# A change to a kernel

A Trainium2 kernel in raw Bass. Each change is traced through the code before it is run; then its result is given, and at the end why.

## The inputs

From the reference program:

~~~python
D_MODEL = 1024
BATCH = 1
SEQ = 1024
DEPTH = 2
N_A_LAYERS = (DEPTH + 1) // 2
N_B_LAYERS = DEPTH // 2
DEEPNORM_ALPHA = (2.0 * DEPTH) ** 0.25
DEEPNORM_BETA = (8.0 * DEPTH) ** -0.25
LN_EPS = 1e-5
RMS_EPS = 1e-5
GLA_HEADS = 4
GLA_DK_TOTAL = D_MODEL // 2
GLA_DV_TOTAL = D_MODEL
GLA_DK = GLA_DK_TOTAL // GLA_HEADS
GLA_DV = GLA_DV_TOTAL // GLA_HEADS
GLA_GATE_RANK = 16
GLA_GATE_TAU = 16.0
GLA_CHUNK = 64
GLA_IN = 2 * GLA_DK_TOTAL + 2 * GLA_DV_TOTAL + GLA_GATE_RANK
SWA_GROUPS = ((128, 1), (512, 4), (2048, 16))
SWA_N_GROUPS = len(SWA_GROUPS)
SWA_HEAD_DIM = 128
SWA_Q_HEADS = 8
SWA_KV_HEADS = 2
SWA_REP = SWA_Q_HEADS // SWA_KV_HEADS
SWA_OUT = SWA_Q_HEADS * SWA_HEAD_DIM
SWA_Q_TOTAL = SWA_N_GROUPS * SWA_OUT
SWA_IN = SWA_Q_TOTAL + SWA_OUT
SWA_KV_HALF = SWA_N_GROUPS * SWA_KV_HEADS * SWA_HEAD_DIM
SWA_KV_TOTAL = 2 * SWA_KV_HALF
SWA_BLOCK = 128
ROPE_THETA = 10000.0
N_MIXERS = 2
RMS_EPS_2 = 1e-6
Q_BLOCK = 128
MAX_POS_OFFSET = 4096
DA_HEADS = 8
def setup_inputs(seed=0):
    out = dict(first_inputs(seed))
    for name, value in second_inputs(seed + 1).items():
        if name != "x":
            out[name + "_2"] = value
    return out
def setup_inputs(seed=0):
    import zlib
    import numpy as np
    out = dict(_drawn_inputs(seed))
    spreads = {}
    factors = {'gla_w_a2': 2.706,
     'gla_b_a2': 6.492,
     'gla_norm_g': 8.0,
     'norm_g0_2': 6.451,
     'lam_q1_2': 7.681,
     'lam_k1_2': 5.957,
     'lam_q2_2': 5.891,
     'lam_k2_2': 8.0,
     'subln_g_2': 6.041,
     'ada_b1_2': 5.0,
     'norm_g1_2': 8.0,
     'q_a_norm_g_2': 8.0,
     'kv_a_norm_g_2': 8.0,
     'final_norm_g_2': 2.965}
    for name, (base, spread) in spreads.items():
        noise = np.random.default_rng([zlib.crc32(name.encode()), seed]).standard_normal(out[name].shape)
        drawn = base * np.exp(spread * noise) if base else spread * noise
        out[name] = __import__('jax').numpy.asarray(drawn.astype(out[name].dtype))
    for name, factor in factors.items():
        out[name] = (out[name] * factor).astype(out[name].dtype)
    return out
~~~

## The kernel

This version passes the check below. Parts that the changes do not touch are left out, as marked.

~~~python
import math
from collections import namedtuple
from contextlib import ExitStack
import numpy as np
import concourse.bass as bass
from concourse import mybir
F32 = mybir.dt.float32
F32R = mybir.dt.float32r
I32 = mybir.dt.int32
ALU = mybir.AluOpType
ACT = mybir.ActivationFunctionType
AX = mybir.AxisListType
P = 128
S = 1024
D = 1024
KT = D // P
NT = S // P
# ... lines 18 to 25 left out
SWA_HEADS, SWA_KV, SWA_GROUPS = 8, 2, ((128, 1), (512, 4), (2048, 16))
DA_HEADS, DA_QK = 8, 64
MLA_HEADS, MLA_Q_LORA, MLA_KV_LORA, MLA_NOPE, MLA_ROPE = 8, 384, 256, 128, 64
LAMBDA_INIT = 0.8 - 0.6 * math.exp(-0.3 * 0)
SLOTS = dict(gate=2, gla=6 * GLA_HEADS, out0=8, swa=SWA_KV * (6 + 16), out1=8, da=4 * DA_HEADS, out2=8,
             mla_in=6 + 8, mla=2 + 8, out3=8)
FIRST, _n = {}, 0
for _name, _count in SLOTS.items():
    FIRST[_name] = _n
    _n += _count
N_SLOTS = _n
# ... lines 37 to 46 left out
        self.x_t, self.w_slots, self.vecs_in, self.ident_in, self.c_in, self.ada_t = (
            d[n] for n in ("x_t", "w_slots", "vecs_in", "ident_in", "c_in", "ada_t"))
# ... lines 49 to 55 left out
def weight_stream(nc, g, block, name, per=2):
    lo, hi = FIRST[name] + 4, min(FIRST[name] + SLOTS[name] + 4, N_SLOTS)
    n_pairs = (hi - lo) // 2
    def loads(sp):
        if n_pairs <= 0:
            return
        with sp.Fori(0, n_pairs) as i:
            for u in range(2):
                sp.wait_ge(g.raw_free, i * 2 + (lo + u - 1))
                sp.dma_start(g.w_raw[:, u, :], g.w_slots[bass.ds(i * 2 + (lo + u), 1), :, :]
                             .rearrange("o p n -> (o p) n")).then_inc(g.raw_full[u], 16)
# ... lines 67 to 69 left out
def pool_product(nc, out, in0, in1, op):
    for c in column_parts(4):
        last = nc.gpsimd.tensor_tensor(out[:, c], in0[:, c], in1[:, c], op)
    return last
def pool_high(nc, out, raw):
    for c in column_parts(2):
        nc.gpsimd.tensor_scalar(out[:, c], raw[:, c], 1.0, 0.0, ALU.mult, ALU.add)
def split_slot(nc, pool, g, base, off):
    u = base % 2
    pool.wait_ge(g.raw_full[u], off * 8 + 16 * (base // 2 + 1))
    pool.wait_ge(g.slot_done, off + (base - 1))
    pool.sem_inc(g.split_begun, 1)
    pool_high(nc, g.w_hi[:, u, :], g.w_raw[:, u, :])
    pool.drain()
    pool_product(nc, g.w_lo[:, u, :], g.w_raw[:, u, :], g.w_hi[:, u, :], ALU.subtract)\
        .then_inc(g.w_ready, 1)
    pool.drain()
    pool.sem_inc(g.raw_free, 1)
def split_slots(nc, pool, g, name):
    lo, hi = FIRST[name] + 2, min(FIRST[name] + SLOTS[name] + 2, N_SLOTS)
# ... lines 90 to 93 left out
def project_half(nc, g, dst, u, half, x_hi, x_lo, k_tiles=range(KT), first_block=0, signal=None, weights=None):
    n = len(k_tiles)
    both_hi, both_lo = weights or (g.w_hi, g.w_lo)
    for j, k in enumerate(k_tiles):
        w_hi = both_hi[:, u, (first_block + j) * P:(first_block + j + 1) * P]
        w_lo = both_lo[:, u, (first_block + j) * P:(first_block + j + 1) * P]
# ... lines 100 to 113 left out
def gate_phase(nc, g):
    s0 = FIRST["gate"]
    with ExitStack() as ctx:
# ... lines 117 to 122 left out
        def _(sp):
            for i in range(4):
                sp.dma_start(g.o_t[:, 2 * i:2 * i + 2, :], g.x_t[2 * i:2 * i + 2].rearrange("k p s -> p k s"))\
                    .then_inc(x_in[i], 16)
                if i < 2:
                    sp.dma_start(g.w_raw[:, i, :], g.w_slots[i]).then_inc(g.raw_full[i], 16)
            sp.dma_start(g.vecs[:, :], g.vecs_in).then_inc(m.const_in, 16)
            sp.dma_start(g.ident[:, :], g.ident_in).then_inc(m.const_in, 16)
            for u in range(2):
                sp.wait_ge(g.raw_free, u + 1)
                sp.dma_start(g.w_raw[:, u, :], g.w_slots[2 + u]).then_inc(g.raw_full[u], 16)
            sp.wait_ge(g.raw_free, s0 + 3)
            sp.dma_start(g.w_raw[:, 0, :], g.w_slots[s0 + 4]).then_inc(g.raw_full[0], 16)
            sp.wait_ge(m.const_in, 32)
        @block.gpsimd
        def _(pool):
            nc.gpsimd.memset(g.ones[:, :], 1.0).then_inc(m.ones_ready, 1)
            for u in range(2):
                pool.wait_ge(g.raw_full[u], 16)
                pool.sem_inc(g.split_begun, 1)
                pool_high(nc, g.w_hi[:, u, :], g.w_raw[:, u, :])
                pool.drain()
                pool_product(nc, g.w_lo[:, u, :], g.w_raw[:, u, :], g.w_hi[:, u, :], ALU.subtract)\
                    .then_inc(g.w_ready, 1)
                pool.drain()
                pool.sem_inc(g.raw_free, 1)
            split_slot(nc, pool, g, s0 + 2, 0)
        @block.tensor
        def _(pe):
            pe.wait_ge(m.ones_ready, 1)
            keep_busy(nc, g, g.pj[:, 0, :], 40)
            pe.wait_ge(g.w_ready, s0 + 1)
# ... lines 155 to 163 left out
            pe.wait_ge(g.w_ready, s0 + 2)
# ... lines 165 to 179 left out
        def _(dve):
            for k in range(KT):
                dve.wait_ge(m.x_hi_ready, k + 1)
                nc.vector.tensor_tensor(g.x_lo[:, k, :], g.o_t[:, k, :], g.x_hi[:, k, :], ALU.subtract).then_inc(m.x_lo_ready, 1)
            dve.wait_ge(m.a_hi_ready, 1)
            nc.vector.tensor_tensor(a_lo[:, 0, :], g.pj[:, 0, :], a_hi[:, 0, :], ALU.subtract).then_inc(m.a_lo_ready, 1)
# ... lines 186 to 190 left out
def gla_phase(nc, g):
    s0 = FIRST["gla"]
    N_ROWS = 48
    with ExitStack() as ctx:
        sb = lambda n, shape, dt=F32: ctx.enter_context(nc.sbuf_tensor(n, shape, dt))
# ... lines 196 to 229 left out
        def _(sp):
# ... lines 231 to 234 left out
            sp.wait_ge(g.raw_free, s0 + 2)
            sp.dma_start(g.w_raw[:, 1, :], g.w_slots[s0 + 3]).then_inc(g.raw_full[1], 16)
            weight_stream(nc, g, block, "gla")(sp)
        @block.tensor
        def _(pe):
            def start_slot(h, j):
                pe.wait_ge(g.w_ready, h * 6 + (s0 + j + 1))
# ... lines 242 to 257 left out
            def out_products(k):
                if k == 0:
                    pe.wait_ge(g.w_ready, s0 + GLA_HEADS * 6 + 2)
# ... lines 261 to 372 left out
        def _(act):
            act.sem_inc(m.ms_read, 1)
# ... lines 375 to 465 left out
        def _(pool):
            split_slot(nc, pool, g, s0 + 1, 0)
            with pool.Fori(0, GLA_HEADS) as h:
# ... lines 469 to 489 left out
                pool_product(nc, qe[:, :], qe[:, :], q_t[:, :], ALU.mult).then_inc(m.qe_ready, 1)
# ... lines 491 to 495 left out
                pool_product(nc, kd_t[:, :], kd_t[:, :], k_t[:, :], ALU.mult).then_inc(m.kdt_ready, 1)
# ... lines 497 to 499 left out
        def _(dve):
# ... lines 501 to 516 left out
            dve.sem_inc(m.head_end, 1)
# ... lines 518 to 542 left out
            for h in range(GLA_HEADS):
# ... lines 544 to 549 left out
                def sub(n):
# ... lines 551 to 557 left out
                    nc.vector.tensor_tensor(d_[:, :, :w // 2], ref, view[:, :, :w // 2], ALU.subtract).then_inc(m.subs, 1)
# ... lines 559 to 586 left out
                nc.vector.tensor_tensor(kd_t[:, :].rearrange("p (n w) -> p n w", w=CHUNK),
                                        last[:, :, CHUNK - 1:CHUNK].broadcast_to([P, CHUNKS, CHUNK]), last,
                                        ALU.subtract).then_inc(m.kde_ready, 1)
# ... lines 590 to 611 left out
                if h == GLA_HEADS - 1:
                    for k in range(GLA_EARLY):
                        dve.wait_ge(m.o_hi_ready, k + 1)
                        nc.vector.scalar_tensor_tensor(out=g.x_lo[:, k, :], in0=g.o_t[:, k, :], scalar=0.5, in1=g.x_hi[:, k, :],
                                                       op0=ALU.mult, op1=ALU.subtract).then_inc(m.o_lo_ready, 1)
# ... lines 617 to 625 left out
                dve.sem_inc(m.head_end, 1)
# ... lines 627 to 637 left out
def last_weights(g, slot):
    free = [g.x_lo[:, r, :] for r in (4, 5, 6)] + [g.x_hi[:, r, :] for r in range(7)]
    return (g.w_hi[:, slot, :], g.w_lo[:, slot, :]) if slot < 2 else tuple(free[2 * (slot - 2):2 * (slot - 2) + 2])
EARLY = {3: (KT - 1, ((0, 0), (0, 1), (1, 0))), 0: (GLA_EARLY, ((0, 0), (0, 1), (1, 0), (1, 1))), 1: (KT - 1, ((0, 0), (0, 1))), 2: (KT - 1, ((0, 0), (0, 1)))}
def out_phase(nc, g, idx):
    s0 = FIRST[f"out{idx}"]
    center, rms, final = idx < 2, idx > 0, idx == 3
    both = center and rms
    first, begun = EARLY[idx]
    to_split = KT if final else first
    split_of = lambda half, k: half * (KT - first) + k - first + 1
    N_ROWS = 24
    with ExitStack() as ctx:
        sb = lambda n, shape, dt=F32: ctx.enter_context(nc.sbuf_tensor(f"out{idx}_" + n, shape, dt))
        n_own = 1 if final else KT - 2
        own_hi, own_lo = sb("w_hi", [P, n_own, S], F32R), sb("w_lo", [P, n_own, S], F32R)
        if idx == 0:
            g.swa_ahead = (own_hi[:, 3, :], own_hi[:, 4, :])
# ... lines 656 to 658 left out
        acc2 = sb("sum2", [P, 2, HALF]) if center else acc
        sq2 = sb("squares2", [P, 2, HALF]) if both else sq
        names = ("hi_ready split unit_done evac sums_ready sq_ready sq_used "
                 + "acc_ready sum_done var_ready rs_ready scaled " * center + "sq2_ready sq2_used acc3_ready " * both
                 + "ss2_done rs2_ready " * rms + "h_scaled " * (rms and not final) + "h_ready x_out " * final
                 + "x_ready x_out hi2_ready lo2_ready " * (not final) + "tables " * center).split()
        m = semaphores(nc, f"out{idx}_", names)
        res_in = [nc.alloc_semaphore(f"out{idx}_res{i}") for i in range(8)]
        block = ctx.enter_context(nc.Block())
        at, t = g.at, g.o_t
        residual = g.x_t if idx == 0 else g.x_res
        cols = (slice(0, HALF), slice(HALF, S))
        bank = lambda b: at[:, b * HALF:(b + 1) * HALF]
        pj_bank = lambda b: g.pj[:, b // 2, cols[b % 2]] if b < 4 else bank(b - 4)
        operand = lambda k: last_operand(g, k) if final else (g.x_hi[:, k, :], g.x_lo[:, k, :])
        BANK = [4, 5, 0, 1, 2, 3, 0, 1, 6, 2, 3, 0, 1, 2, 3, 0] if final else [0, 1] * KT if (1, 0) in begun else [0, 1, 2, 3] * (KT // 2)
        if (1, 0) in begun and not final:
            BANK[KT:] = (2, 3, 0, 1, 0, 1, 2, 3)
        LAST_IN_BANK = [max((j for j in range(n) if BANK[j] == BANK[n]), default=None) for n in range(2 * KT)]
# ... lines 678 to 684 stand in the diff
        PASS_TWO = {11: (0, 1), 12: (2, 3), 13: (4, 5), 14: (6, 7)}
        @block.sync
        def _(sp):
            def load_residual(half):
                for i in range(4):
                    if 2 * i + 1 >= to_split:
                        sp.wait_ge(m.split, split_of(half, 2 * i + 1))
                    sp.dma_start(t[:, 2 * i:2 * i + 2, cols[half]], residual[2 * i:2 * i + 2, :, cols[half]].rearrange("k p s -> p k s"))\
                        .then_inc(res_in[half * 4 + i], 16)
            def load_weights(lo, hi):
                for slot in range(lo, min(hi, N_SLOTS)):
# ... lines 696 to 702 stand in the diff
            if idx == 0:
                for dst, src in ((g.swa_cos, g.swa_cos_in), (g.swa_sin, g.swa_sin_in), (g.swa_band, g.swa_band_in)):
                    sp.dma_start(dst[:, :], src).then_inc(m.tables, 16)
                for b in range(2):
                    sp.dma_start(tmp[b::2, 0, 0:P], g.swa_blocks_in[b * P // 2:(b + 1) * P // 2, :]).then_inc(m.tables, 16)
            elif idx == 1:
                for dst, n in ((g.cos, 0), (g.sin, 1)):
                    sp.dma_start(dst[:, :], g.rope_d[n]).then_inc(m.tables, 16)
            load_weights(s0 + KT + 2, s0 + KT + 4)
            for half in range(2):
                for i in range(4):
                    if final:
# ... lines 715 to 721 left out
            if center:
                sp.wait_ge(m.tables, 80 if idx == 0 else 32)
        @block.gpsimd
        def _(pool):
            def split(slot, hi, lo):
                u = slot % 2
                pool.wait_ge(g.raw_full[u], 16 * (slot // 2 + 1))
                pool.sem_inc(g.split_begun, 1)
                pool_high(nc, hi, g.w_raw[:, u, :])
                pool.drain()
# ... lines 732 to 738 stand in the diff
                    pool.wait_ge(g.slot_done, s0 + u + 1)
                    split(s0 + KT + u, *w_of(u))
                if both:
                    for l, done in ((2, 4), (3, KT)):
                        pool.wait_ge(g.slot_done, s0 + done)
                        split(s0 + KT + l, *g.da_weights[l])
                if idx == 0:
                    pool.wait_ge(g.slot_done, s0 + KT - 1)
                    split(s0 + KT + 2, *g.swa_ahead)
                elif idx == 2:
                    split(s0 + KT + 2, g.mla_ahead_hi[:, 0, :], g.mla_ahead_lo[:, 0, :])
        @block.tensor
        def _(pe):
            def products(dst, w_hi, w_lo, half, k):
                w = slice(k * P, (k + 1) * P)
                x_hi, x_lo = operand(k)
                nc.tensor.matmul(dst, w_hi[:, w], x_hi[:, cols[half]], start=(k == 0), stop=False)
                nc.tensor.matmul(dst, w_hi[:, w], x_lo[:, cols[half]], start=False, stop=False)
                return nc.tensor.matmul(dst, w_lo[:, w], x_hi[:, cols[half]], start=False, stop=(k == KT - 1))
            def unit(half, slot):
                n = half * KT + slot
                if half == 0:
                    pe.wait_ge(g.w_ready, s0 + slot + 1)
                if LAST_IN_BANK[n] is not None:
                    pe.wait_ge(m.evac, LAST_IN_BANK[n] + 1)
                for k in range(first if (half, slot) in begun else 0, KT):
# ... lines 765 to 768 left out
                    mm = products(pj_bank(BANK[n]), *w_of(slot), half, k)
# ... lines 770 to 772 left out
            def first_sum(half):
                if center:
                    pe.wait_ge(m.acc_ready, half + 1)
                    column_sums(acc[:, half, :], bank(2 * half)).then_inc(m.sum_done, 1)
            def second_sum(half):
                pe.wait_ge(m.sums_ready, half + 1)
                column_sums(acc2[:, half, :], bank(2 * half + 1)).then_inc(m.sum_done if center else m.ss2_done, 1)
            def next_slot(half, ks, us=(0,)):
                for k in ks:
                    pe.wait_ge(m.lo2_ready, half * KT + k + 1)
                    for u in us:
                        if k == 0:
                            if half == 0:
                                pe.wait_ge(g.w_ready, s0 + KT + 1 + u)
                            pe.wait_ge(m.evac, UNITS - 3 + 2 * u + half)
                        mm = products(g.pj[:, u, cols[half]], g.w_hi[:, u, :], g.w_lo[:, u, :], half, k)
# ... lines 789 to 814 left out
            elif final:
# ... lines 816 to 826 left out
        def _(act):
# ... lines 828 to 847 left out
            def pass_one(half, k):
                n, x = half * KT + k, t[:, k, cols[half]]
                act.wait_ge(m.scaled, n + 1)
                nc.scalar.activation(x, x, ACT.Identity, bias=vec(g, f"ln_b{idx}", k)).then_inc(m.x_ready, 1)
# ... lines 852 to 891 left out
        def _(dve):
            for half in range(2):
                for k in range(to_split, KT):
                    dve.wait_ge(m.hi_ready, split_of(half, k))
                    nc.vector.scalar_tensor_tensor(out=g.x_lo[:, k, cols[half]], in0=t[:, k, cols[half]], scalar=0.5,
                                                   in1=g.x_hi[:, k, cols[half]], op0=ALU.mult, op1=ALU.subtract).then_inc(m.split, 1)
            def evacuate(n):
# ... lines 899 to 914 left out
                else:
# ... lines 916 to 918 left out
                    if not final:
                        dve.drain()
                        dve.sem_inc(m.x_ready, 1)
            def add_square(n):
                half, k = divmod(n, KT)
                if k >= 1:
# ... lines 925 to 928 left out
                    if k == KT - 1:
                        dve.drain()
                        dve.sem_inc(m.sums_ready, 1)
            def add_square2(k):
                if k >= 1:
# ... lines 934 to 937 left out
                    if k == KT - 1:
                        dve.drain()
                        dve.sem_inc(m.acc3_ready, 1)
# ... lines 941 to 950 left out
            def low(half, k):
                dve.wait_ge(m.hi2_ready, half * KT + k + 1)
                if rms:
                    shift = (idx - 1) * N_ROWS + k
                    nc.vector.scalar_tensor_tensor(out=g.x_lo[:, k, cols[half]], in0=tmp[:, k % 2, :], scalar=g.mod[:, shift:shift + 1],
                                                   in1=g.x_hi[:, k, cols[half]], op0=ALU.add, op1=ALU.subtract).then_inc(m.lo2_ready, 1)
# ... lines 957 to 987 left out
                        nc.vector.scalar_tensor_tensor(out=x, in0=x, scalar=vec(g, "final", k), in1=r, op0=ALU.mult, op1=ALU.mult)\
# ... lines 989 to 1039 left out
def swa_phase(nc, g):
    s0 = FIRST["swa"]
    HEADS = SWA_HEADS // SWA_KV
# ... lines 1043 to 1049 left out
    with ExitStack() as ctx:
        sb = lambda n, shape, dt=F32: ctx.enter_context(nc.sbuf_tensor(n, shape, dt))
# ... lines 1052 to 1098 left out
        def _(sp):
            def load(slot, u):
                sp.wait_ge(g.raw_free, slot + (s0 + 4 - 1))
                sp.dma_start(g.w_raw[:, u, :], g.w_slots[bass.ds(slot + (s0 + 4), 1), :, :].rearrange("o p n -> (o p) n"))\
                    .then_inc(g.raw_full[u], 16)
# ... lines 1104 to 1168 left out
        def _(pe):
            def piece(slot, u, e, *free, dst=proj, weights=None):
                half, q = divmod(e, 4)
                w_hi, w_lo = weights or (g.w_hi[:, u, :], g.w_lo[:, u, :])
                if q == 0:
                    if half == 0:
                        pe.wait_ge(g.w_ready, slot + (s0 + 1))
# ... lines 1176 to 1192 left out
            def alone(kv):
                pending = None
                before = "k"
                if kv == 0:
                    pe.sem_inc(m.half_done, 2)
# ... lines 1198 to 1215 left out
            def head(kv, hh, h, nxt):
# ... lines 1217 to 1226 left out
                def scores(i):
# ... lines 1228 to 1240 left out
                    mm.then_inc(m.s_done, 1)
# ... lines 1242 to 1247 left out
                def weighted(i):
# ... lines 1249 to 1264 left out
                    mm.then_inc(m.pv_done, 1)
                def out_products(k):
                    if k == 0:
                        pe.wait_ge(g.w_ready, s0 + SLOTS["swa"] + 2)
# ... lines 1269 to 1308 left out
        def _(act):
            act.sem_inc(m.pt_evac, 2)
# ... lines 1311 to 1343 left out
            def head(kv, hh, h, nxt):
# ... lines 1345 to 1370 left out
                def take_p(i):
                    w = len(parts(i))
                    act.wait_ge(m.t_done, h * N + (i + 1))
                    act.wait_ge(m.pv_done, h * N + (i + 1))
# ... lines 1375 to 1408 left out
        def _(dve):
# ... lines 1410 to 1412 left out
            dve.sem_inc(m.sm_done, 2)
            dve.sem_inc(m.o_taken, 1)
            dve.sem_inc(m.pv_done, 2)
# ... lines 1416 to 1431 left out
            def head(kv, hh, h, nxt):
                z = hh * 4 + (kv * PER_KV + 9)
                def turn_q(j, half):
                    if nxt:
                        if half == 0:
                            dve.wait_ge(m.s_done, h * N + LAST_OF[j])
                        cosine(j, z + (1 + j), half)
                def shift(i):
# ... lines 1440 to 1448 left out
                    dve.wait_ge(m.s_done, h * N + (i + 1))
# ... lines 1450 to 1458 left out
                def out_low(lo, hi):
                    for k in range(lo, hi):
                        dve.wait_ge(m.o_hi_ready, k + 1)
                        nc.vector.scalar_tensor_tensor(out=g.x_lo[:, k, :], in0=g.o_t[:, k, :], scalar=0.5, in1=g.x_hi[:, k, :],
                                                       op0=ALU.mult, op1=ALU.subtract).then_inc(m.o_lo_ready, 1)
# ... lines 1464 to 1474 left out
                nc.vector.tensor_tensor(spread(lse[:, :]), spread(lse[:, :]), dense(nm[:, :]), ALU.subtract).then_inc(m.lse_ready, 1)
# ... lines 1476 to 1486 left out
                nc.vector.tensor_tensor(ee[:, 0, :], lse_t[0:NT, :], top[:, :], ALU.subtract)
                nc.vector.tensor_tensor(in_order(ee[:, 1, :], d1), by_token(nat[:, 0, :], d1), in_order(top[:, :], d1), ALU.subtract)
                nc.vector.tensor_tensor(in_order(ee[:, 2, :], d2), by_token(nat[:, 1, :], d2), in_order(top[:, :], d2), ALU.subtract)\
# ... lines 1490 to 1512 left out
                dve.wait_ge(m.pv_done, h * N + (N + 2))
# ... lines 1514 to 1521 left out
def da_phase(nc, g):
    s0 = FIRST["da"]
    SCALE = DA_QK ** -0.5
    L, HEADS = 4, DA_HEADS
    with ExitStack() as ctx:
        sb = lambda n, shape, dt=F32: ctx.enter_context(nc.sbuf_tensor("da_" + n, shape, dt))
        own = (slice(0, DA_QK), slice(DA_QK, P))
        cols = (slice(0, HALF), slice(HALF, S))
        q_hi, q_lo, k_hi, k_lo = [sb(n, [P, 2, S], F32R) for n in ("q_hi_", "q_lo_", "k_hi_", "k_lo_")]
# ... lines 1531 to 1537 left out
        names = ("vec_in dots_ready exp_ready half_done j_act j_dve q_swapped k_swapped turned rope_ready hi_ready "
                 "lo_ready vt_done v_ready th_ready s_done nm_ready exps p_ready t_done t_evac pv_done o_evac sq_ready ss_done "
                 "rs_ready ss_taken final o_hi_ready o_lo_ready").split()
        m = semaphores(nc, "da_", names)
        block = ctx.enter_context(nc.Block())
# ... lines 1543 to 1548 left out
        def heads(engine, head):
            head(0, 0, True, False)
            with engine.Fori(0, (HEADS - 2) // 2) as i:
                head(i * 2 + 1, 1, False, False)
                head(i * 2 + 2, 0, False, False)
            head(HEADS - 1, 1, False, True)
        @block.sync
        def _(sp):
# ... lines 1557 to 1562 left out
            def load(hh, l):
                u = l % 2
                sp.wait_ge(g.raw_free, hh * L + (s0 + 4 + l - 1))
                sp.dma_start(g.w_raw[:, u, :], g.w_slots[bass.ds(hh * L + (s0 + 4 + l), 1), :, :].rearrange("o p n -> (o p) n"))\
                    .then_inc(g.raw_full[u], 16)
            def feed(hh):
                swap(hh, 0)
                load(hh, 0)
                swap(hh, 1)
                for l in range(1, L):
                    load(hh, l)
            for l in range(L):
# ... lines 1575 to 1580 stand in the diff
                pool.wait_ge((m.q_swapped, m.k_swapped)[l], hh * 64 + 64)
                pool_product(nc, swp[:, l, :], swp[:, l, :], g.sin[:, :], ALU.mult)
                pool_product(nc, raw[:, l, :], raw[:, l, :], g.cos[:, :], ALU.mult)
                pool.drain()
                pool_product(nc, raw[:, l, :], raw[:, l, :], swp[:, l, :], ALU.add).then_inc(m.rope_ready, 1)
            def prepare(hh):
                split_slot(nc, pool, g, s0 + 2, hh * L)
                rope(hh, 0)
                split_slot(nc, pool, g, s0 + 3, hh * L)
                rope(hh, 1)
                split_slot(nc, pool, g, s0 + 4, hh * L)
                split_slot(nc, pool, g, s0 + 5, hh * L)
            for l, swapped in enumerate((m.q_swapped, m.k_swapped)):
                pool.wait_ge(swapped, 64)
                pool_product(nc, swp[:, l, :], swp[:, l, :], g.sin[:, :], ALU.mult).then_inc(m.turned, 1)
            split_slot(nc, pool, g, s0 + 4, 0)
# ... lines 1597 to 1602 stand in the diff
                l, half = divmod(e, 2)
                u = l % 2
                if ks[0] == 0:
                    if half == 0:
                        pe.wait_ge(g.w_ready, hh * L + (s0 + l + 1))
                    if l == 0:
                        pe.wait_ge(m.j_dve, hh * 2 + (half + 1))
                    else:
                        pe.wait_ge(m.j_act, hh * 6 + (2 * (l - 1) + half + 1) if taken is None else taken)
                for k in ks:
                    w = slice(k * P, (k + 1) * P)
                    nc.tensor.matmul(proj(half), g.w_hi[:, u, w], g.x_hi[:, k, cols[half]], start=(k == 0), stop=False)
                    nc.tensor.matmul(proj(half), g.w_hi[:, u, w], g.x_lo[:, k, cols[half]], start=False, stop=False)
                    mm = nc.tensor.matmul(proj(half), g.w_lo[:, u, w], g.x_hi[:, k, cols[half]], start=False, stop=(k == KT - 1))
# ... lines 1617 to 1626 left out
            def scores(h, u, n):
# ... lines 1628 to 1631 left out
                for half in range(2):
                    for c in range(2):
                        nc.tensor.matmul(bank(c, half), q_hi[own[c], u, tile], k_hi[own[c], u, cols[half]], start=True, stop=False)
                    for c in range(2):
                        nc.tensor.matmul(bank(c, half), q_lo[own[c], u, tile], k_hi[own[c], u, cols[half]], start=False, stop=False)
                    for c in range(2):
                        mm = nc.tensor.matmul(bank(c, half), q_hi[own[c], u, tile], k_lo[own[c], u, cols[half]], start=False, stop=True)
                mm.then_inc(m.s_done, 1)
# ... lines 1640 to 1646 left out
            def output(h, u, n):
# ... lines 1648 to 1655 left out
                mm.then_inc(m.pv_done, 1)
# ... lines 1657 to 1659 left out
            def out_products(k, slots=(0, 1)):
                if k == 0 and 0 in slots:
                    pe.wait_ge(g.w_ready, s0 + HEADS * L + 2)
                    pe.wait_ge(m.j_dve, HEADS * 2 + 2)
                pe.wait_ge(m.o_lo_ready, k + 1)
                w = slice(k * P, (k + 1) * P)
                for slot in slots:
                    nc.tensor.matmul(proj(slot), g.w_hi[:, slot, w], g.x_hi[:, k, cols[0]], start=(k == 0), stop=False)
                    nc.tensor.matmul(proj(slot), g.w_hi[:, slot, w], g.x_lo[:, k, cols[0]], start=False, stop=False)
                    nc.tensor.matmul(proj(slot), g.w_lo[:, slot, w], g.x_hi[:, k, cols[0]], start=False, stop=False)
# ... lines 1670 to 1704 left out
            def first_piece(l, half):
                w_hi, w_lo = g.da_weights[l]
# ... lines 1707 to 1713 left out
            pe.sem_inc(m.half_done, 2)
            pe.wait_ge(g.w_ready, s0 + 4)
# ... lines 1716 to 1730 left out
        def _(act):
            act.sem_inc(m.t_evac, 1)
            act.sem_inc(m.o_evac, 1)
            act.sem_inc(m.exps, 1)
            act.sem_inc(m.pv_done, 1)
# ... lines 1736 to 1759 left out
            def take_p(h, n, j):
                act.wait_ge(m.t_done, h * (2 * NT) + (2 * n + j + 1))
                if j == 0:
                    act.wait_ge(m.pv_done, h * NT + (n + 1))
# ... lines 1764 to 1769 left out
            def take_o(h, half, first):
                act.wait_ge(m.pv_done, h * NT + (4 * half + 5))
                if not (first and half == 0):
                    act.wait_ge(m.final, h * 2 + half)
# ... lines 1774 to 1780 left out
            def out_high(k):
                act.wait_ge(m.final, 2 * k + 2)
# ... lines 1783 to 1816 left out
            act.sem_inc(m.j_act, 4)
# ... lines 1818 to 1831 left out
        def _(dve):
            dve.sem_inc(m.j_dve, 2)
            dve.sem_inc(m.lo_ready, 2)
# ... lines 1835 to 1849 left out
            def low(hh, u, l):
                dve.wait_ge(m.hi_ready, hh * 2 + (l + 1))
                dst, hi, scale = ((q_lo, q_hi, SCALE), (k_lo, k_hi, 1.0))[l]
# ... lines 1853 to 1858 left out
            def negative_max(h, n, c):
                col = 2 * (n % 2) + c
                if c == 0:
                    dve.wait_ge(m.s_done, h * NT + (n + 1))
# ... lines 1863 to 1873 left out
            def final(h, half):
# ... lines 1875 to 1877 left out
                nc.vector.tensor_tensor(o_half(h, half), o_half(h, half), o[:, :], ALU.mult).then_inc(m.final, 1)
            def out_low(k):
                dve.wait_ge(m.o_hi_ready, k + 1)
                nc.vector.scalar_tensor_tensor(out=g.x_lo[:, k, :], in0=g.o_t[:, k, :], scalar=0.5, in1=g.x_hi[:, k, :],
                                               op0=ALU.mult, op1=ALU.subtract).then_inc(m.o_lo_ready, 1)
# ... lines 1883 to 1917 left out
def mla_in_phase(nc, g):
# ... lines 1919 to 1926 left out
    with ExitStack() as ctx:
        sb = lambda n, shape, dt=F32: ctx.enter_context(nc.sbuf_tensor("mla_" + n, shape, dt))
# ... lines 1929 to 1939 left out
        def _(sp):
            for p in range(4, END + 2):
                sp.wait_ge(g.raw_free, s0 + p - 1)
                sp.dma_start(g.w_raw[:, p % 2, :], g.w_slots[s0 + FROM.get(p, p)]).then_inc(g.raw_full[p % 2], 16)
        @block.gpsimd
        def _(pool):
            def turn_pair(j):
                pool.wait_ge(m.pair_swapped, j + 1)
                pool_product(nc, swp[:, j % 2, :], swp[:, j % 2, :], g.sin[:, :], ALU.mult).then_inc(m.pair_turned, 1)
# ... lines 1949 to 1953 left out
            pool_product(nc, swp[:, 0, :], swp[:, 0, :], g.sin[:, :], ALU.mult).then_inc(m.turned, 1)
# ... lines 1955 to 1961 left out
        def _(pe):
# ... lines 1963 to 1988 left out
            for l in range(2, N_L + 1):
                pe.wait_ge(g.w_ready, s0 + l + 1)
# ... lines 1991 to 1999 left out
            for kind, i in ORDER:
                pe.wait_ge(g.w_ready, s0 + POS[kind, i] + 1)
# ... lines 2002 to 2053 left out
        def _(dve):
            def low(l):
                dve.wait_ge(m.hi_ready, l + 1)
                nc.vector.tensor_tensor(g.lat_lo[:, l, :], raw[:, l, :], g.lat_hi[:, l, :], ALU.subtract).then_inc(m.lat_ready, 1)
# ... lines 2058 to 2070 left out
            dve.sem_inc(m.gate_done, 1)
# ... lines 2072 to 2095 left out
def mla_phase(nc, g):
    s0, o0 = FIRST["mla"], FIRST["out3"]
    SCALE = (MLA_NOPE + MLA_ROPE) ** -0.5
    N_Q, N_KV = MLA_Q_LORA // P, MLA_KV_LORA // P
    PAIRS = MLA_HEADS // 2
    with ExitStack() as ctx:
        sb = lambda n, shape, dt=F32: ctx.enter_context(nc.sbuf_tensor("mla_" + n, shape, dt))
        q_hi, q_lo, k_hi, k_lo = (g.x_hi[:, j, :] for j in range(4))
# ... lines 2104 to 2109 left out
        own = (slice(0, MLA_ROPE), slice(MLA_ROPE, P))
# ... lines 2111 to 2130 left out
        def _(sp):
            weight_stream(nc, g, block, "mla")(sp)
            for slot in (4, 5):
                sp.wait_ge(g.raw_free, o0 + slot - 1)
                sp.dma_start(g.w_raw[:, (o0 + slot) % 2, :], g.w_slots[o0 + slot]).then_inc(g.raw_full[(o0 + slot) % 2], 16)
        @block.gpsimd
        def _(pool):
# ... lines 2138 to 2141 left out
            def split_out(slot):
                u = (o0 + slot) % 2
                hi, lo = last_weights(g, slot)
                pool.wait_ge(g.raw_full[u], 16 * ((o0 + slot) // 2 + 1))
                pool.sem_inc(g.split_begun, 1)
                pool_high(nc, hi, g.w_raw[:, u, :])
                pool.drain()
                pool_product(nc, lo, g.w_raw[:, u, :], hi, ALU.subtract).then_inc(g.w_ready, 1)
                pool.drain()
                pool.sem_inc(g.raw_free, 1)
# ... lines 2152 to 2160 left out
        def _(pe):
# ... lines 2162 to 2171 left out
            def scores(h, n):
# ... lines 2173 to 2186 left out
                mm.then_inc(m.s_done, 1)
            def head(h, last):
# ... lines 2189 to 2205 left out
                def output(half):
# ... lines 2207 to 2212 left out
                    mm.then_inc(m.pv_done, 1)
                def out_products(half, slot, rows):
                    if rows[0] == 0:
                        pe.wait_ge(g.w_ready, o0 + slot + 1)
                        pe.wait_ge(m.exps, h * NT + NT - 1 + half)
                    w_hi, w_lo = last_weights(g, slot)
# ... lines 2219 to 2232 left out
                if not last:
                    pe.wait_ge(g.w_ready, h + (s0 + 4))
# ... lines 2235 to 2257 left out
            pe.wait_ge(g.w_ready, s0 + 3)
# ... lines 2259 to 2266 left out
        def _(act):
            def pair_high(j):
                for c in range(2):
                    hi = nc.scalar.copy(pe_both[own[c], 2 * j + c, :], q_pe[own[c], j, :])
                hi.then_inc(m.pe_hi_ready, 1)
            def take_q(h):
                act.wait_ge(m.proj_done, h * 2 + 1)
                nc.scalar.copy(q_hi, q_bank).then_inc(m.hi_ready, 1)
# ... lines 2275 to 2280 left out
            def head(i, u, last):
                h = i * 2 + u
                def take_p(n):
                    if n % 4 == 0:
                        act.wait_ge(m.pv_done, h * 2 + n // 4)
# ... lines 2286 to 2320 left out
        def _(dve):
            dve.sem_inc(m.o_taken, 1)
# ... lines 2323 to 2330 left out
            def lower_k(h):
                dve.wait_ge(m.hi_ready, h * 2 + 2)
                nc.vector.tensor_tensor(k_lo, k_bank, k_hi, ALU.subtract).then_inc(m.lo_ready, 1)
            def head(i, u, last, first):
                h = i * 2 + u
                def lower_p(n):
                    for r in (2 * n, 2 * n + 1):
                        dve.wait_ge(m.pt_high, h * R + (r + 1))
                        nc.vector.tensor_tensor(quarter(pt_lo, r), by_tile(turn(r)), quarter(pt_hi, r), ALU.subtract).then_inc(m.pt_evac, 1)
                def out_low(i, c):
                    k = min(i, KT - 1)
                    dve.wait_ge(m.o_hi_ready, i + 1)
                    hi, lo = last_operand(g, k)
                    nc.vector.scalar_tensor_tensor(out=lo[:, c], in0=g.o_t[:, k, c], scalar=0.5, in1=hi[:, c], op0=ALU.mult, op1=ALU.subtract)\
                        .then_inc(m.o_lo_ready, 1)
                def take_output(half):
                    dve.wait_ge(m.pv_done, h * 2 + (half + 1))
                    o = g.o_t[:, bass.ds(h, 1), cols[half]].rearrange("p o s -> p (o s)")
                    nc.vector.tensor_tensor(o, o, out, ALU.mult).then_inc(m.o_taken, 1)
                for n in range(NT + 2):
# ... lines 2351 to 2354 left out
                    if n < NT:
                        b = n % 2
                        dve.wait_ge(m.s_done, h * NT + (n + 1))
# ... lines 2358 to 2362 left out
                    if n == 1:
                        dve.wait_ge(m.vh_ready, h + 1)
                        nc.vector.tensor_tensor(v_lo[:, :, :].rearrange("p t d -> p (t d)"), v_bank,
                                                v_hi[:, :, :].rearrange("p t d -> p (t d)"), ALU.subtract).then_inc(m.v_ready, 1)
# ... lines 2367 to 2389 left out
def drain_stream(nc, g, name):
    last = min((FIRST[name] + SLOTS[name] if name else 0) + 4, N_SLOTS)
    with nc.Block() as block:
        @block.sync
        def _(sp):
            for u in range(2):
                sp.wait_ge(g.raw_full[u], 16 * (last // 2))
def build(nc, d, stop=None):
    g = Program(d)
    ctx = ExitStack()
    with ctx:
        sb = lambda n, shape, dt=F32: ctx.enter_context(nc.sbuf_tensor(n, shape, dt))
        sem = lambda n: ctx.enter_context(nc.semaphore(n))
        g.x_hi, g.x_lo = sb("x_hi", [P, KT, S], F32R), sb("x_lo", [P, KT, S], F32R)
        g.w_hi, g.w_lo = sb("w_hi", [P, 2, S], F32R), sb("w_lo", [P, 2, S], F32R)
        g.w_raw = sb("w_raw", [P, 2, S])
# ... lines 2406 to 2408 left out
        g.pj = ctx.enter_context(nc.psum_tensor("pj", [P, 2, S], F32))
        g.at = ctx.enter_context(nc.psum_tensor("at", [P, 2 * S], F32))
        g.raw_full = [sem("raw_full0"), sem("raw_full1")]
        g.raw_free, g.split_begun, g.w_ready, g.slot_done = (sem(n) for n in ("raw_free", "split_begun", "w_ready", "slot_done"))
# ... lines 2413 to 2416 left out
        with ExitStack() as gla:
            g.b = gla.enter_context(nc.sbuf_tensor("gate_cumsum", [P, GLA_HEADS, S], F32))
            g.level_mask = gla.enter_context(nc.sbuf_tensor("level_mask", [P, len(LEVELS) + 1, P], F32))
# ... lines 2420 to 2425 left out
        with ExitStack() as swa:
            own = lambda n, width: swa.enter_context(nc.sbuf_tensor(n, [P, width], F32))
            g.swa_cos, g.swa_sin, g.swa_band, g.swa_blocks = own("swa_cos", S), own("swa_sin", S), own("swa_band", 6 * P), own("swa_blocks", P)
# ... lines 2429 to 2431 left out
            swa_phase(nc, g)
        if stop == "swa":
            return drain_stream(nc, g, "swa")
        g.cos, g.sin = sb("rope_cos", [P, S]), sb("rope_sin", [P, S])
        g.neg_lambda, g.subln = sb("neg_lambda", [P, 1]), sb("subln_scaled", [P, 1])
        with ExitStack() as da_weights:
            own = lambda n: da_weights.enter_context(nc.sbuf_tensor("da_" + n, [P, 2, S], F32R))
            g.q_hi, g.q_lo, g.k_hi, g.k_lo = own("q_hi"), own("q_lo"), own("k_hi"), own("k_lo")
        g.da_weights = {2: (g.q_hi[:, 1, :], g.k_lo[:, 1, :]), 3: (g.q_lo[:, 1, :], g.k_hi[:, 1, :])}
        out_phase(nc, g, 1)
        if stop == "out1":
# ... lines 2443 to 2448 stand in the diff
        with ExitStack() as ahead:
            own = lambda n, rows, dt: ahead.enter_context(nc.sbuf_tensor("mla_ahead_" + n, [P, rows, S], dt))
            own("below", 17, F32)
            g.mla_ahead_hi, g.mla_ahead_lo = own("hi", 1, F32R), own("lo", 1, F32R)
        out_phase(nc, g, 2)
        if stop == "out2":
            return drain_stream(nc, g, "out2")
        g.k_pe_hi, g.k_pe_lo = sb("mla_k_pe_hi", [P, S], F32R), sb("mla_k_pe_lo", [P, S], F32R)
        with ExitStack() as mla:
            g.lat_hi, g.lat_lo = (mla.enter_context(nc.sbuf_tensor(n, [P, 5, S], F32R)) for n in ("mla_latents_hi", "mla_latents_lo"))
            with ExitStack() as front:
                g.q_pe = front.enter_context(nc.sbuf_tensor("mla_q_pe", [P, MLA_HEADS // 2, S], F32))
# ... lines 2461 to 2468 left out
def layout(inputs):
# ... lines 2470 to 2479 left out
    at = FIRST["gla"]
# ... lines 2481 to 2483 left out
    slots[FIRST["out0"]:FIRST["out0"] + 8] = slots_of(a["gla_w_out"][0])
# ... lines 2485 to 2487 left out
    at = FIRST["swa"]
# ... lines 2489 to 2494 left out
    slots[FIRST["out1"]:FIRST["out1"] + 8] = slots_of(a["swa_w_out"][0])
    w_da = slots_of(a["w_in0_2"])
    for h in range(DA_HEADS):
        for l in range(4):
            slots[FIRST["da"] + 4 * h + l] = w_da[l * DA_HEADS + h]
    slots[FIRST["out2"]:FIRST["out2"] + 8] = slots_of(a["w_out0_2"])
    w, n_l, at = a["w_in1_2"], MLA_Q_LORA + MLA_KV_LORA, FIRST["mla_in"]
# ... lines 2502 to 2505 left out
    at = FIRST["mla"]
# ... lines 2507 to 2512 left out
    slots[FIRST["out3"]:FIRST["out3"] + 8] = slots_of(a["w_out1_2"])
# ... lines 2514 to 2523 left out
    for name, v_ in (("b_a2", a["gla_b_a2"]), ("gla_norm", a["gla_norm_g"]), ("ln_g0", a["ln_g"][0]), ("ln_b0", a["ln_b"][0]),
                     ("ln_g1", a["ln_g"][1]), ("ln_b1", a["ln_b"][1]), ("norm_g0", a["norm_g0_2"]), ("ada_b0", a["ada_b0_2"]),
                     ("subln", a["subln_g_2"]), ("norm_g1", a["norm_g1_2"]), ("ada_b1", a["ada_b1_2"]),
                     ("q_a_norm", a["q_a_norm_g_2"]), ("kv_a_norm", a["kv_a_norm_g_2"]), ("final", a["final_norm_g_2"])):
# ... lines 2528 to 2569 left out
~~~

## The check

Each version is built for the chip and then run in the instruction-level simulator with its race detector on. The run must end, and the outputs must be finite and agree with the reference within bounds. A version can fail by a data race, a semaphore race, a deadlock, NaN or inf, wrong values, a read of memory that it has not written, or a refusal by the build. The simulator fills memory that was never written with NaN and refuses most reads of bytes that still belong to an earlier tile.

## Change 1, to the kernel above

~~~diff
--- before.py
+++ after.py
@@ -678,7 +678,9 @@
         if final:
             w_of = lambda k: last_weights(g, k) if k < KT - 1 else (own_hi[:, 0, :], own_lo[:, 0, :])
         else:
-            w_of = lambda k: (g.w_hi[:, k, :], g.w_lo[:, k, :]) if k < 2 else (own_hi[:, k - 2, :], own_lo[:, k - 2, :])
+            own = (0, 2, 1, 3, 4, 5) if idx == 2 else range(KT - 2)
+            w_of = lambda k: (g.w_hi[:, k, :], g.w_lo[:, k, :]) if k < 2 else g.out2_ahead[k - 2] if idx == 2 and k < 4 \
+                else (own_hi[:, own[k - 2], :], own_lo[:, own[k - 2], :])
         UNITS = 2 * KT
         IDLE = {0: {5: 4, 6: 7}, 1: {7: 7}, 2: {7: 6}, 3: {}}[idx]
         PASS_ONE = {10: (0, 1), 11: (2, 3), 12: (4, 5), 13: (6, 7)}
@@ -696,7 +698,7 @@
                     sp.wait_ge(g.raw_free, slot - 1)
                     sp.dma_start(g.w_raw[:, slot % 2, :], g.w_slots[slot]).then_inc(g.raw_full[slot % 2], 16)
             load_residual(0)
-            if not final:
+            if idx < 2:
                 load_weights(s0 + 4, s0 + 6)
             load_residual(1)
             load_weights(s0 + 6, s0 + KT + 2)
@@ -732,7 +734,7 @@
                 pool_product(nc, lo, g.w_raw[:, u, :], hi, ALU.subtract).then_inc(g.w_ready, 1)
                 pool.drain()
                 pool.sem_inc(g.raw_free, 1)
-            for k in range(4 if final else 2, KT):
+            for k in range(4 if rms and not center else 2, KT):
                 split(s0 + k, *w_of(k))
             if not final:
                 for u in range(2):
@@ -1575,6 +1577,10 @@
                 load(0, l)
             with sp.Fori(0, HEADS - 1) as i:
                 feed(i + 1)
+            for u in range(2):
+                slot = FIRST["out2"] + 4 + u
+                sp.wait_ge(g.raw_free, slot - 1)
+                sp.dma_start(g.w_raw[:, u, :], g.w_slots[slot]).then_inc(g.raw_full[u], 16)
         @block.gpsimd
         def _(pool):
             def rope(hh, l):
@@ -1597,6 +1603,17 @@
             split_slot(nc, pool, g, s0 + 5, 0)
             with pool.Fori(0, HEADS - 1) as i:
                 prepare(i + 1)
+            pool.wait_ge(m.s_done, (HEADS - 1) * NT)
+            pool.wait_ge(m.pv_done, (HEADS - 1) * NT + 1)
+            for u, (hi, lo) in enumerate(g.out2_ahead):
+                slot = FIRST["out2"] + 2 + u
+                pool.wait_ge(g.raw_full[u], 16 * (slot // 2 + 1))
+                pool.sem_inc(g.split_begun, 1)
+                pool_high(nc, hi, g.w_raw[:, u, :])
+                pool.drain()
+                pool_product(nc, lo, g.w_raw[:, u, :], hi, ALU.subtract).then_inc(g.w_ready, 1)
+                pool.drain()
+                pool.sem_inc(g.raw_free, 1)
         @block.tensor
         def _(pe):
             def piece(hh, e, ks, taken=None):
@@ -2443,6 +2460,9 @@
             return drain_stream(nc, g, "out1")
         nc.clear_and_free_semaphores(sorted(set(free) - set(nc.free_semaphores)))
         nc.all_engine_barrier()
+        with ExitStack() as ahead:
+            place = ahead.enter_context(nc.sbuf_tensor("out2_ahead", [P, 9, S], F32R))
+        g.out2_ahead = ((place[:, 0, :], place[:, 6, :]), (place[:, 2, :], place[:, 8, :]))
         da_phase(nc, g)
         if stop == "da":
             return drain_stream(nc, g, "da")
~~~

### Trace

1. Hunks in order.
- H1 (`out_phase`): for idx 2, `w_of(2)` and `w_of(3)` become `g.out2_ahead[0]` and `[1]`. Slots 4..7 use `own_hi/own_lo` rows `own[2..5]` = 1, 3, 4, 5.
- H2: `load_weights(s0+4, s0+6)` runs only for idx 0 and 1; touches `w_raw`, `raw_free`, `raw_full`.
- H3: the Pool split loop starts at 4 when `rms and not center` (idx 2 and 3); touches `w_ready`, `raw_free`, `split_begun`.
- H4 (`da_phase`, SP): two loads of slots out2+4, out2+5 into `w_raw[:, u]`.
- H5 (`da_phase`, Pool): waits on `s_done` and `pv_done`, then splits slots out2+2, out2+3 into `out2_ahead`.
- H6 (`build`): tensor `out2_ahead` [128, 9, 1024] F32R, allocated and freed at once; rows (0, 6) and (2, 8) are used.

2. Slot numbers. gate 0, gla 2, out0 26, swa 34 (44 slots), out1 78, da 86, out2 118. For idx 0: center true, rms false, loop from 2. For idx 1: center true, loop from 2. For idx 3: from 4. Only idx 2 changes.

3. Stream counts in da. `load(hh, l)` loads slot 90+4hh+l; the last is hh=7, l=3: slot 121. `prepare(7)` splits 88+28=116 up to 91+28=119. So slots 120 and 121 are in `w_raw` at the old end of da, and H5 now splits them.
- Slot 120, u=0: wait `raw_full[0] >= 16*61`. Slots 0, 2, ..., 120 make 61 loads. Slot 121, u=1: 121//2+1=61, also matching.
- H4 slot 122, u=0: wait `raw_free >= 121`, reached after the split of slot 120, the reader of `w_raw[:, 0]`. Slot 123 waits for 122, the split of 121. Load 122 is issued only after Pool passed its wait on 976, so that wait has one source.
- In `out_phase(2)`: H2 removes loads 122 and 123 with their waits; H3 starts at slot 122, waiting `16*62`, the increment of H4's DMA. `load_weights(s0+6, ...)` waits `raw_free >= 123` for slot 124. PE waits `w_ready >= 121` and 122 for slots 120 and 121. Every slot is loaded once and split once.

4. Can the new waits be met? `scores` increments `s_done` once per (h, n): 64 in all, 56 is reached after head 6. `pv_done` starts at 1 from `act.sem_inc(m.pv_done, 1)`; 57 means all outputs of head 6. Neither needs a Pool instruction placed after `prepare(7)`. No cycle arises.

5. What does `out2_ahead` overlay in da? It is freed before `da_phase`, whose first allocations are `q_hi_, q_lo_, k_hi_, k_lo_`, 8 KiB per partition each, two rows of 4 KiB. With allocation from the same base: row 0 = `q_hi_[:,0]`, row 2 = `q_lo_[:,0]`, row 4 = `k_hi_[:,0]`, row 6 = `k_lo_[:,0]`, row 8 = the first 4 KiB of the next tensor. That tensor is declared in lines 1531 to 1537, left out. The existing `da_weights` use rows 1, 7, 3, 5, the u=1 halves. `heads` gives head 6 u=0 and head 7 u=1, so rows 0, 2, 6 last serve head 6.

6. Are the readers of rows 0, 2, 6 finished? `scores` reads `q_hi`, `q_lo`, `k_hi`, `k_lo` at `[own[c], u]`, and `mm.then_inc(m.s_done, 1)` sits on the last matmul. The matmuls of `scores` start at partitions 0 and 64, two row tiles. The Trainium skill, "TensorE: Matmul & The Clock Gate", states that matmuls start and end in program order even across tiles, so one increment on the last is sound. `s_done >= 56` therefore covers every read by head 6. The writes by ACT and DVE to these rows came before those matmuls, through `hi_ready` and `lo_ready`. After head 7 no further head is projected, so no printed line writes the u=0 rows again.

7. Row 8. The wait `pv_done >= 57` covers readers in `output` through head 6, which fits a double-buffered value tensor at u=0. Whether row 8 is such a buffer, or one that head 7 still uses, stands in lines 1531 to 1537 and 1648 to 1655, left out. No printed line shows a conflicting access.

8. Reads under the new name. `pool_high` writes `hi` in both column parts, `pool.drain()`, then `pool_product` reads `hi` and `w_raw` and writes all of `lo`. In `out_phase(2)`, `products` reads `place` rows 0, 6, 2, 8 under the name that wrote them, after `w_ready`. Pool writes F32R SBUF from F32 SBUF, the same operand kinds as `split_slot`; no PSUM is touched.

9. What overlays those rows in `out_phase(2)`? Its first allocations start at the same base: `own_hi` takes rows 0..5, `own_lo` rows 6..11. Row 0 = `own_hi[0]`, row 6 = `own_lo[0]`, row 2 = `own_hi[2]`, row 8 = `own_lo[2]`. Splits of slots 4..7 write `own` rows 1, 3, 4, 5: physical rows 1, 3, 4, 5 and 7, 9, 10, 11. None meets 0, 2, 6, 8. The later splits go to `w_of(u)` for u<2 (`g.w_hi`, `g.w_lo`) and to `mla_ahead` at rows 17 and 18. The ahead weights survive until PE reads them in both halves.

10. Do the early out2 products need slots 2 or 3? `EARLY[2]` lists (0,0) and (0,1); `out_products` uses `g.w_hi[:, slot]` for slots 0 and 1 and waits `w_ready >= 120`. H5 does not touch `g.w_hi`, so it needs no `slot_done` wait. `w_ready` reaching 121 and 122 earlier leaves the wait on 120 met by the split of slot 119, in Pool order after a drain. Any remaining lines on extra slots (1670 to 1704) are left out.

11. Neighbours on Pool: before H5 stands `split_slot` for 119, ending in drain and `raw_free` increment; after H5 the block ends. `split_begun` gains the same two increments, only earlier; no printed line waits on it. DMA 122 and 123 may be in flight when the da block ends, into the persistent `w_raw`; the wait on `raw_full` in step 3 orders their readers. Space does not grow: 36 KiB is freed before da allocates.

12. Weighing. Counts match, the waits are reachable, and the layouts in da and out2 agree row for row. The riskiest new access is the write of `place[:, 8, :]` over da's fifth tensor, closed by `pool.wait_ge(m.pv_done, (HEADS - 1) * NT + 1)` as far as the printed lines reach; rows 0, 2, 6 are closed by the `s_done` wait. A data race on row 8 is the remaining possibility, resting on unseen lines. The forecast is a pass.

Verdict before the run: it passes the check (chance of passing: 70 in 100).

### Result

The version passed the check. It also gave the right result on a Trainium2 chip.

## Why change 1 passed

A near version read memory that it had not written, or went out of bounds:

~~~text
RuntimeError: Attempt to read data for sbuf tensor out2_w_hi (id: 99) accessed memory that's potentially conflicting with
  - da_q_hi_ (line 1528, 
~~~

From that version to this one:

~~~diff
--- before.py
+++ after.py
@@ -680,5 +680,6 @@
         else:
             own = (0, 2, 1, 3, 4, 5) if idx == 2 else range(KT - 2)
-            w_of = lambda k: (g.w_hi[:, k, :], g.w_lo[:, k, :]) if k < 2 else (own_hi[:, own[k - 2], :], own_lo[:, own[k - 2], :])
+            w_of = lambda k: (g.w_hi[:, k, :], g.w_lo[:, k, :]) if k < 2 else g.out2_ahead[k - 2] if idx == 2 and k < 4 \
+                else (own_hi[:, own[k - 2], :], own_lo[:, own[k - 2], :])
         UNITS = 2 * KT
         IDLE = {0: {5: 4, 6: 7}, 1: {7: 7}, 2: {7: 6}, 3: {}}[idx]
@@ -1605,5 +1606,5 @@
             pool.wait_ge(m.s_done, (HEADS - 1) * NT)
             pool.wait_ge(m.pv_done, (HEADS - 1) * NT + 1)
-            for u, (hi, lo) in enumerate(((q_hi[:, 0, :], k_lo[:, 0, :]), (q_lo[:, 0, :], v[:, 0, :, :].rearrange("p t d -> p (t d)").bitcast(F32R)))):
+            for u, (hi, lo) in enumerate(g.out2_ahead):
                 slot = FIRST["out2"] + 2 + u
                 pool.wait_ge(g.raw_full[u], 16 * (slot // 2 + 1))
@@ -2460,4 +2461,7 @@
         nc.clear_and_free_semaphores(sorted(set(free) - set(nc.free_semaphores)))
         nc.all_engine_barrier()
+        with ExitStack() as ahead:
+            place = ahead.enter_context(nc.sbuf_tensor("out2_ahead", [P, 9, S], F32R))
+        g.out2_ahead = ((place[:, 0, :], place[:, 6, :]), (place[:, 2, :], place[:, 8, :]))
         da_phase(nc, g)
         if stop == "da":
~~~

The change could most easily have broken where the split weights of slots 120 and 121 pass from `da_phase` to `out_phase(nc, g, 2)`. The deciding rule is the simulator's, stated in the check and shown by the message: most reads are refused when the bytes still belong to another tensor.

The near version wrote through da's own tensors, `q_hi[:, 0, :]`, `k_lo[:, 0, :]`, `q_lo[:, 0, :]` and `v[:, 0, :, :]`, and read through `own_hi[:, own[k - 2], :]`. For slot 2, `own[0]` is 0, so `products` read row 0 of `out2_w_hi` where Pool had last written as `da_q_hi_`. The message names these two tensors.

This version writes with `enumerate(g.out2_ahead)` and reads with `g.out2_ahead[k - 2] if idx == 2 and k < 4`, so both go through `place`. The map `own = (0, 2, 1, 3, 4, 5)` sends slots 4 to 7 to rows 1, 3, 4, 5 of `own_hi` and `own_lo`, clear of rows 0, 2, 6, 8 of `place`. The waits `s_done >= 56` and `pv_done >= 57` hold the overwrite until head 6, the last head with u=0, has read those rows.

The message shows the near version addressing one place under two names, `out2_w_hi` and `da_q_hi_`; no run of it on a chip is shown.

The trace in hindsight. Step 8 decided it: the rows are read "under the name that wrote them", the property the near version lacked. Step 9 cleared the overlay by `own_hi` and `own_lo`. Steps 5 and 9 assumed that allocation restarts at the freed base; the message, pairing `out2_w_hi` with `da_q_hi_`, supports that. Steps 5 and 7 rested on left-out lines for row 8: the near version's `v[:, 0, :, :]` makes the value buffer at u=0 the likely occupant, and the run with the race detector reported no race there. Step 10 also left unseen lines open, the rest of da's TensorE code; the pass shows no fault from them.

To carry over. When data is written in one phase and read in the next through SBUF that freed tensors overlay, check that the write and the read use the same tensor name. Then map every overlaying tensor row by row, and find the wait that follows each row's last earlier reader.
